# A change to a kernel

A Trainium2 kernel in raw Bass. Each change is traced through the code before it is run; then its result is given, and at the end why.

## The inputs

From the reference program:

~~~python
D_MODEL = 1024
BATCH = 1
SEQ = 256
DEPTH = 1
ATTN_HEADS = 8
HEAD_DIM = 64
ATTN_WIDTH = ATTN_HEADS * HEAD_DIM
Q_BLOCK = 128
POOL_WINDOWS = (2, 4, 8, 16)
POOL_GROUPS = len(POOL_WINDOWS)
POOL_WIDTH = D_MODEL - ATTN_WIDTH
POOL_GROUP_DIM = POOL_WIDTH // POOL_GROUPS
IN_WIDTH = 3 * ATTN_WIDTH + ATTN_HEADS + POOL_WIDTH
N_EXPERT_GROUPS = 4
EXPERTS_PER_GROUP = 8
TOP_K_EXPERT = 2
D_EXPERT = 256
N_MOD = 6
EPS = 1e-6
NEG_INF = -1e30
FGATE_BIAS_INIT = 3.0
CHUNK = 64
SB_HEADS = 8
SB_HEAD_DIM = 64
SB_WIDTH = SB_HEADS * SB_HEAD_DIM
HG_HEADS = 4
HG_HEAD_DIM = 128
HG_WIDTH = HG_HEADS * HG_HEAD_DIM
N_BRANCH = 2
D_FF = 4 * D_MODEL
IN_COLS = 3 * SB_WIDTH + 4 * HG_WIDTH + N_BRANCH * D_MODEL
_drawn_inputs = setup_inputs
def setup_inputs(seed=0):
    out = dict(first_inputs(seed))
    for name, value in second_inputs(seed + 1).items():
        if name != "x":
            out[name + "_2"] = value
    return out
def setup_inputs(seed=0):
    import zlib
    import numpy as np
    out = dict(_drawn_inputs(seed))
    spreads = {}
    factors = {'norm_mix_g': 6.121,
     'norm_ffn_g': 4.22,
     'b_fgate': 47.405,
     'b_router_group': 8.0,
     'b_router_expert': 8.0,
     'b_gate_2': 6.14,
     'lb_logits_2': 3.237,
     'hg_norm_g_2': 3.585}
    for name, (base, spread) in spreads.items():
        noise = np.random.default_rng([zlib.crc32(name.encode()), seed]).standard_normal(out[name].shape)
        drawn = base * np.exp(spread * noise) if base else spread * noise
        out[name] = __import__('jax').numpy.asarray(drawn.astype(out[name].dtype))
    for name, factor in factors.items():
        out[name] = (out[name] * factor).astype(out[name].dtype)
    return out
~~~

## The kernel

This version passes the check below. Parts that the changes do not touch are left out, as marked.

~~~python
import concourse.bass as bass
from concourse import mybir
from contextlib import ExitStack, contextmanager
# ... lines 4 to 16 stand in the diff
    p = np.arange(128)[:, None]
    f = np.arange(128)[None, :]
# ... lines 19 to 22 left out
    t["o32"] = np.full((128, 128), 1.0 / 32)
    t["ones"] = np.ones((128, 128))
# ... lines 25 to 33 stand in the diff
    for l in range(7):
        h = 1 << l
# ... lines 36 to 38 left out
    return np.ascontiguousarray(np.concatenate([np.asarray(t[n], np.float32) for n, _ in CONSTS], 1))
# ... lines 40 to 51 left out
        self.sem, self.n = sem, 0
# ... lines 53 to 57 left out
    def last(self):
        return self.sem, self.n
class Uncounted:
    def then_inc(self, sem, n):
        return self
# ... lines 63 to 76 left out
def flat(x):
    return x.rearrange("p a b -> p (a b)")
def build(nc, a, out):
    fp, fr, i32 = mybir.dt.float32, mybir.dt.float32r, mybir.dt.int32
    ACT, ALU, AX = mybir.ActivationFunctionType, mybir.AluOpType, mybir.AxisListType
    root = ExitStack()
    with root:
        def tensors(ctx):
            return lambda name, shape, dt=fp: ctx.enter_context(nc.sbuf_tensor(name, shape, dt))
# ... lines 86 to 93 stand in the diff
        wlo = [tensors(halves)(f"wlo{i}", [128, 2048], fr) for i in range(NS)]
        halves.close()
        raw += [sb(f"raw{NR + i}", [128, 2048]) for i in range(2 * NS)]
        cst = sb("cst", [128, NCONST])
        C, o_ = {}, 0
        for name, n in CONSTS:
            C[name] = cst[:, o_:o_ + n]
            o_ += n
# ... lines 102 to 109 stand in the diff
        cact = sb("cact", [128, 8])
        gcol = sb("gcol", [128, 4, 8])
# ... lines 112 to 114 left out
        ss = sb("ss", [128, 2])
        rs = sb("rs", [128, 2])
# ... lines 117 to 123 stand in the diff
        xn = t1("xn", [128, 2, 1024])
        bfg = t1("bfg", [128, 8])
# ... lines 126 to 144 left out
        acc = [t1(f"acc{i}", [128, 512]) for i in range(3)]
# ... lines 146 to 148 left out
        t2 = tensors(p2)
        big = t2("big", [128, 2, 32])
        OH = [t2(f"OH{i}", [128, 2, 32]) for i in range(2)]
        MK = t2("MK", [128, 2, 32])
        RK = t2("RK", [128, 2, 32])
        CN = t2("CN", [128, 32])
        r4 = [t2(f"r4{i}", [128, 2, 4]) for i in range(2)]
        r8 = [t2(f"r8{i}", [128, 2, 8]) for i in range(4)]
        r2 = [t2(f"r2{i}", [128, 2]) for i in range(6)]
        flagf = t2("flagf", [128, 1])
        RL = t2("RL", [128, 2, 36])
        ym = t2("ym", [128, 2, 1024])
# ... lines 161 to 163 left out
        t2a = tensors(p2a)
        WR = t2a("WR", [128, 8, 36])
        RB = t2a("RB", [128, 36])
        G = [t2a(f"G{i}", [128, 8, 256]) for i in range(2)]
        aT = [XT[:, i, :] for i in range(2)]
# ... lines 169 to 183 stand in the diff
        AT1 = XT[:, 0:2, 128:192]
        WT1 = ym[0:64, 1, 256:512]
# ... lines 186 to 190 left out
        Y = flat(gates[:, :, :]).rearrange("p (k t d) -> p k t d", k=2, t=2)
        xn2 = ta("xn2", [128, 2, 1024])
# ... lines 193 to 231 left out
        pieces = []
# ... lines 233 to 241 left out
        pieces += ada_block(4) + ada_block(5)
        pieces += [("w", w_out, b, k) for k in (1, 0) for b in range(2)]
# ... lines 244 to 254 stand in the diff
        for b in range(2):
            pieces += [("w", a["w_o_hg_2"], b, 0)]
# ... lines 257 to 266 left out
        split_no = {}
        for i in range(NP):
# ... lines 269 to 280 stand in the diff
            slot.append(k)
            in_slot[k] = i
        def low_on_pool(i):
            j = split_no[i]
# ... lines 285 to 297 stand in the diff
        steps = []
        def counter(name):
            steps.append(Steps(sem(name)))
# ... lines 301 to 305 left out
        moe_pe, moe_act, moe_dve = counter("moe_pe"), counter("moe_act"), counter("moe_dve")
        rt_dve = counter("rt_dve")
        x_pe, x_act, x_dve = counter("x_pe"), counter("x_act"), counter("x_dve")
        hyb_pe, hyb_act, hyb_dve, hyb_pool = counter("hyb_pe"), counter("hyb_act"), counter("hyb_dve"), counter("hyb_pool")
        ff_pe, ff_act, ff_dve = counter("ff_pe"), counter("ff_act"), counter("ff_dve")
        counting = [True]
        def at(name):
            if counting[0]:
                return Steps.count.get(name, (hi_made.sem, 1))
            return Steps.count[name]
        def landed(i):
# ... lines 317 to 324 stand in the diff
            def __init__(self, ids):
                self.ids, self.k = ids, 0
            def take(self, e, name):
                k = self.ids[self.k % len(self.ids)]
                self.k += 1
                if k in holder:
                    e.wait_ge(*at(("read", holder[k])))
                holder[k] = name
                bank_of[name] = k
                return ps[k]
        def bank(name):
            return ps[bank_of.get(name, 0)]
        def mm(e, o, l, r, start, stop):
            return e.matmul(o, l, r, start=start, stop=stop, skip_group_check=True)
# ... lines 339 to 342 left out
        def turn(e, o, x, p=128):
            return e.transpose(o, x, C["ident"][0:p, 0:p])
        def b3(x, n):
            return x.rearrange("p (a b) -> p a b", b=1).broadcast_to([128, x.shape[1], n])
        def row2(x):
            return x.rearrange("p (a b) -> p a b", a=1).broadcast_to([128, 2, x.shape[1]])
        def sp_load(e, upto):
            while cur["sp"] < min(upto, NP):
                i = cur["sp"]
                cur["sp"] += 1
                kind, w, b, k = pieces[i]
                r = ring[slot[i]]
                if earlier[i] is not None:
# ... lines 356 to 362 stand in the diff
        def sp_small(e, name, dst, src):
            e.dma_start(dst, src).then_inc(small[name], 16)
        def act_pieces(e, upto):
            while cur["act"] < upto:
                i = cur["act"]
                cur["act"] += 1
                kind, w, b, k = pieces[i]
# ... lines 370 to 400 left out
        def dve_pieces(e, upto):
            while cur["dve"] < upto:
                i = cur["dve"]
                cur["dve"] += 1
                kind, w, b, k = pieces[i]
                r = ring[slot[i]]
                if kind == "w" and not low_on_pool(i):
                    low_part(e, i, lo_dve)
                if kind == "ada" and k == 1 and b not in (0, 4):
                    dve_ada(e, b - 1)
# ... lines 411 to 416 left out
                e.tensor_tensor(d, d, p[:, :], ALU.add).then_inc(*mix_dve(("read", ("ada", b)), ("mod", b)))
# ... lines 418 to 438 left out
        def pe_ada(e, banks, b):
# ... lines 440 to 443 left out
            if b in (4, 5, 10, 11):
                mm(e, p[:, :], C["o32"], s[:, :], True, True).then_inc(*mix_pe(("ada_sum", b), ("accread", b)))
            else:
                for q in range(3):
# ... lines 448 to 456 stand in the diff
            e.activation(rs[:, t:t + 1], rs[:, t:t + 1], ACT.Exp, scale=-0.5).then_inc(*steps_((name, "rs", t)))
        def dve_scale(e, t, dst, steps_, name):
            e.wait_ge(*at((name, "rs", t)))
            e.tensor_scalar(dst[:, t, :], X[:, t, :], rs[:, t:t + 1], None, ALU.mult).then_inc(*steps_((name, "xn", t)))
# ... lines 461 to 468 left out
        def dve_columns(e, acols, bcols, steps_, name, parts=True):
# ... lines 470 to 486 left out
            e.tensor_tensor(XL[:, sl, :], XT[:, sl, :], XH[:, sl, :], ALU.subtract).then_inc(*steps_((name, "ready", q)))
# ... lines 488 to 492 left out
        def feature_major(e, banks, j, xname, steps_, name, between=None):
# ... lines 494 to 508 left out
        def token_major(e, banks, j, xname, steps_, name, between=None):
# ... lines 510 to 643 left out
            e.tensor_scalar(FF[:, :, 24:32], pf, -1.0, None, ALU.mult).then_inc(*mix_dve(("read", "cum"), "FF"))
# ... lines 645 to 685 left out
                    e.tensor_tensor(d, p[:, :], GTM[:, cs], ALU.mult).then_inc(*mix_dve(("read", ("mixed_out", t, b))))
# ... lines 687 to 707 left out
            e.tensor_copy(pT[b][:, :], p[:, 0:384]).then_inc(*mix_dve(("read", ("pt", h)), ("pT", h)))
# ... lines 709 to 827 left out
        def pe_mix_part(e, b, t, kb, j, first):
# ... lines 829 to 831 left out
            for c in range(4):
                e.wait_ge(*at(("cat", 4 * kb + c)))
                w = slice(512 * c, 512 * c + 512)
                i = mm3(e, ps[4 + 2 * b + t][:, :], (XH[:, 4 * kb + c, x], XL[:, 4 * kb + c, x]), (h[:, w], l[:, w]),
# ... lines 836 to 857 stand in the diff
                act_stat(e, t, at(("x1", t, 1)), moe_act, "n2")
# ... lines 859 to 864 left out
            e.activation(r4[1][:, :, :], r4[1][:, :, :], ACT.Exp).then_inc(*moe_act("lg_exp"))
            e.wait_ge(*at("ev_diff"))
            e.activation(r2[4][:, :], r2[4][:, :], ACT.Exp).then_inc(*moe_act("ev_exp"))
# ... lines 868 to 891 stand in the diff
            if g >= 2:
                e.wait_ge(*at(("gu", 2 * (g - 2) + 1)))
            for c in (2 * q, 2 * q + 1):
                e.activation(G[g % 2][:, c, :], p[:, 256 * (c % 2):256 * (c % 2) + 256], ACT.Identity, bias=BF[:, c:c + 1],
                             scale=AF[:, c:c + 1]).then_inc(*moe_act(*[("read", ("g", g, q)), ("G", g, q)] if c % 2 else []))
# ... lines 897 to 900 left out
        def dve_moe(e):
# ... lines 902 to 913 left out
            e.tensor_tensor(XNL[:, :, :], ym[:, :, :], XNH[:, :, :], ALU.subtract).then_inc(*rt_dve("xnl"))
# ... lines 915 to 922 stand in the diff
                    e.wait_ge(*at(("act_turned", y - 1)))
# ... lines 924 to 934 stand in the diff
                        e.wait_ge(*at(("act_turned", y - 2)))
# ... lines 936 to 943 stand in the diff
                e.wait_ge(*step.last())
                e.tensor_reduce(mx_[:, :], src, AX.X, ALU.max).then_inc(*step())
                e.wait_ge(*step.last())
                e.tensor_tensor(hot[:, :, :], src, b3(mx_[:, :], n), ALU.is_equal).then_inc(*step())
                e.wait_ge(*step.last())
                e.tensor_tensor(hot[:, :, :], hot[:, :, :], row2(C["desc"][:, 8 - n:8]), ALU.mult).then_inc(*step())
# ... lines 950 to 983 left out
            e.tensor_copy(CN[:, :], p[:, 64:96]).then_inc(*step(("read", "rank")))
# ... lines 985 to 990 left out
            e.tensor_tensor(r2[4][:, :], r2[2][:, :], r2[1][:, :], ALU.subtract).then_inc(*step("ev_diff"))
        def dve_pick(e, g):
            if g >= 2:
# ... lines 994 to 1017 stand in the diff
            e.tensor_reduce(r2[3][:, :], r4[1][:, :, :], AX.X, ALU.add).then_inc(*step())
            e.wait_ge(*step.last())
            e.reciprocal(r2[3][:, :], r2[3][:, :]).then_inc(*step())
            e.wait_ge(*at("ev_exp"))
            e.tensor_scalar(r2[0][:, :], r2[4][:, :], 1.0, None, ALU.add).then_inc(*step())
            e.wait_ge(*step.last())
            e.reciprocal(r2[0][:, :], r2[0][:, :]).then_inc(*step())
            e.wait_ge(*step.last())
            e.tensor_tensor(wgt[:, 0, :], r2[0][:, :], r2[3][:, :], ALU.mult).then_inc(*step())
            e.wait_ge(*step.last())
            e.tensor_tensor(wgt[:, 1, :], wgt[:, 0, :], r2[4][:, :], ALU.mult).then_inc(*step())
            e.wait_ge(*step.last())
# ... lines 1030 to 1038 stand in the diff
            pe_ada(e, banks, 11)
            p = banks.take(e, "route")
            e.wait_ge(*loaded("wr"))
            for c in range(8):
                e.wait_ge(*at(("n2", "T", c // 2)))
# ... lines 1044 to 1050 stand in the diff
            mm(e, p[:, 32:64], C["su"], MK[:, 1, :], False, True)
# ... lines 1052 to 1086 stand in the diff
            e.wait_ge(*at("xnh"))
            e.wait_ge(*at("xnl"))
            for c in (2 * q, 2 * q + 1):
                o = p[:, 256 * (c % 2):256 * (c % 2) + 256]
                cs = slice(128 * c, 128 * c + 128)
                mm(e, o, XNH[:, 0, cs], SS[g % 2][:, 0, :], True, False)
                mm(e, o, XNH[:, 1, cs], SS[g % 2][:, 1, :], False, False)
                mm(e, o, XNL[:, 0, cs], SS[g % 2][:, 0, :], False, False)
# ... lines 1095 to 1119 stand in the diff
            e.sem_clear(x_go[name])
        def overflow(e, name, body, steps_):
# ... lines 1122 to 1134 left out
        def sp_overflow(e):
            e.wait_ge(*at("flag"))
            f = e.value_load(flag[0:1, 0:1], min_val=0, max_val=1)
            with e.If(f > 0):
                for r_ in range(NE + 1):
                    e.wait_ge(x_met, len(x_go))
                    e.sem_clear(x_met)
                    for s_ in (x_pe.sem, x_act.sem, x_dve.sem, x_landed):
                        e.sem_clear(s_)
# ... lines 1144 to 1157 stand in the diff
                    e.tensor_scalar(W1[:, t, :], C["iota1"], M1[:, t, 0:1], OH[0][:, t, 0:1], ALU.is_equal, ALU.mult).then_inc(
                        *x_dve(("x", "picked", r)))
                e.wait_ge(*at(("x", "gathered", r)))
# ... lines 1161 to 1163 left out
                e.wait_ge(*at(("x", "silu", r)))
                e.tensor_tensor(A1, S1, ps[1][0:64, 256:512].rearrange("p (a b) -> p a b", a=4), ALU.mult).then_inc(
                    *x_dve(("x", "act", r)))
# ... lines 1167 to 1185 stand in the diff
                e.tensor_copy(x_[:, :, 0:31], RK[:, :, 0:31]).then_inc(*x_dve())
                e.wait_ge(*x_dve.last())
# ... lines 1188 to 1191 left out
        def pe_extra(e):
            for r in ROUNDS:
                e.wait_ge(*at(("x", "picked", r)))
                for c in range(8):
                    o, cs = ps[0][:, 64 * c:64 * c + 64], slice(128 * c, 128 * c + 128)
                    mm(e, o, XNH[:, 0, cs], XS[:, 0, :], True, False)
                    mm(e, o, XNH[:, 1, cs], XS[:, 1, :], False, False)
                    mm(e, o, XNL[:, 0, cs], XS[:, 0, :], False, False)
# ... lines 1200 to 1248 stand in the diff
            pool_pieces(e, 148)
            pool_decays(e, 2)
# ... lines 1251 to 1253 left out
        def pool_decays(e, hd):
# ... lines 1255 to 1277 left out
            e.tensor_scalar(e7[:, 1, :], bc[:, 1, :], -1.0, T[1], ALU.mult, ALU.add).then_inc(*hyb_pool())
            e.wait_ge(*hyb_pool.last())
            e.tensor_scalar(e7[:, 0, :], e6[:, 0, :], T[1], None, ALU.add).then_inc(*hyb_pool(("decays", hd)))
# ... lines 1281 to 1292 stand in the diff
                e.wait_ge(*at(("s2", t)))
                e.activation(rq[:, t:t + 1], sq2[:, t:t + 1], ACT.Ln, bias=C["eps"], scale=1.0 / D).then_inc(*hyb_act())
                e.wait_ge(*hyb_act.last())
                e.activation(rq[:, t:t + 1], rq[:, t:t + 1], ACT.Exp, scale=-0.5).then_inc(*hyb_act(("rq", t)))
            act_high(e, hyb_act, "n3")
            e.wait_ge(*at("lb_less"))
            e.activation(lb[:, :], lb[:, :], ACT.Exp).then_inc(*hyb_act("lb_exp"))
            act_pieces(e, 136)
# ... lines 1301 to 1406 left out
        def act_gate(e, base, q):
# ... lines 1408 to 1413 left out
            for n in (2 * q, 2 * q + 1):
                o = 256 * (n % 2)
                e.activation(gates[:, base + n, :], bank(("gate", base, q))[:, o:o + 256], ACT.Identity,
                             bias=nbg[:, base + n:base + n + 1]).then_inc(
                    *hyb_act(*[("read", ("gate", base, q))] if n % 2 else []))
        def act_sigmoids(e, o):
# ... lines 1420 to 1422 left out
            e.activation(g, g, ACT.Sigmoid).then_inc(*hyb_act(("sig", o)))
            e.preload_act_table_set("natural_log_exp_and_others")
        SB_PIECES = [154, 154, 154, 156, 156, 158, 158, 159, 159, 160, 160]
# ... lines 1426 to 1449 stand in the diff
                e.tensor_scalar(xn2[:, t, :], Y[:, 1, t, :], q_, None, ALU.mult).then_inc(*hyb_dve(("n3", "xn", t)))
            dve_columns(e, gcol[:, 2, :], None, hyb_dve, "n3")
            for t in range(2):
                e.tensor_scalar(X[:, t, :], Y[:, 1, t, :], rs[:, t:t + 1], None, ALU.mult).then_inc(*hyb_dve(("x_kept", t)))
            e.wait_ge(*loaded("lb"))
# ... lines 1455 to 1488 left out
                e.tensor_tensor_scan(tmpA[:, 256 * h:256 * h + 256], C["reset"], hgb[:, h, :], 0.0, ALU.mult, ALU.add).then_inc(
                    *hyb_dve("b"))
# ... lines 1491 to 1535 left out
                    e.tensor_tensor(d, d, row2(C["st01"]), ALU.mult).then_inc(*hyb_dve(("z_soft", i)))
# ... lines 1537 to 1836 left out
        for engine in (tensor_engine, scalar_engine, vector_engine, pool_engine, sync_engine):
# ... lines 1838 to 1859 left out
    gu = _np.concatenate([x["w_expert_gate"][0], x["w_expert_up"][0]], -1).reshape(32, 8, 128, 512)
    dn = x["w_expert_down"][0].reshape(32, 2, 128, 1024)
    w_exp = _np.concatenate([gu.transpose(0, 2, 1, 3).reshape(32, 128, 4096),
                             dn.transpose(0, 2, 1, 3).reshape(32, 128, 2048)], -1)
# ... lines 1864 to 1905 left out
~~~

## The check

Each version is built for the chip and then run in the instruction-level simulator with its race detector on. The run must end, and the outputs must be finite and agree with the reference within bounds. A version can fail by a data race, a semaphore race, a deadlock, NaN or inf, wrong values, a read of memory that it has not written, or a refusal by the build. The simulator fills memory that was never written with NaN and refuses most reads of bytes that still belong to an earlier tile. The race detector takes semaphore waits and drains, with what follows from them, as order. Queue order serves between TensorE's matmuls and transposes, except in the row-tile case below; on another engine it does not order a compute instruction's write after an earlier compute instruction's read, whatever the distance. It also counts as data races, when nothing orders them, two engines on one PSUM bank and 32-partition quadrant, reads included; two matmuls from different row tiles of one tiling mode into one bank and quadrant; and two Pool instructions in which different Q7 cores both read or both write the same 16 partitions, the cores being counted from each operand's start partition. A wait on an engine's compute instruction covers its earlier compute instructions. Most reads of SBUF or PSUM bytes last written under another tensor's name are refused, padding included.

## Change 1, to the kernel above

~~~diff
--- before.py
+++ after.py
@@ -4,13 +4,12 @@
 import numpy as np
 D = 1024
 NE = 32
-CAP = 64
-LIM = 64
-PASSES = 256 // LIM
+LIM = 32
+MORE = 64
 NR = 5
 NS = 4
 CONSTS = [("ident", 128), ("o32", 128), ("eps", 1), ("su", 128), ("ui", 128), ("ones", 128), ("neg", 256), ("negst", 128),
-          ("iota1", 64), ("desc", 8), ("eid", 32), ("maskA", 8), ("hgm", 1024), ("reset", 256), ("st01", 128)]
+          ("iota1", 64), ("desc", 8), ("maskA", 8), ("hgm", 1024), ("reset", 256), ("st01", 128)]
 NCONST = sum(n for _, n in CONSTS)
 NFIRST = 257
 def const_table():
@@ -25,9 +24,8 @@
     t["neg"] = np.concatenate([np.zeros((128, 128)), np.where(f <= p, 0.0, -1e30)], 1)
     t["negst"] = np.where(p < f, 0.0, -1e30)
     t["st01"] = (p < f)
-    t["iota1"] = np.broadcast_to(np.where(np.arange(64) < LIM, np.arange(1, 65), -1000), (128, 64))
+    t["iota1"] = np.broadcast_to(np.arange(1, 65), (128, 64))
     t["desc"] = np.broadcast_to(np.arange(8, 0, -1), (128, 8))
-    t["eid"] = np.broadcast_to(np.arange(32) * CAP, (128, 32))
     t["maskA"] = (p % 8 == np.arange(8)[None, :]) & (p < 16)
     t["eps"] = np.full((128, 1), 1e-6)
     m = [p == f]
@@ -86,8 +84,8 @@
         def sem(name):
             return root.enter_context(nc.semaphore(name))
         sb = tensors(root)
-        ps = [root.enter_context(nc.psum_tensor(f"ps{i}", [128, 512], fp)) for i in range(8)]
-        ydram = nc.dram_tensor("y_scratch", [NE * CAP, D], fp, kind="Internal").ap()
+        psum = root.enter_context(nc.psum_tensor("psum", [128, 4096], fp))
+        ps = [psum[:, 512 * i:512 * i + 512] for i in range(8)]
         raw = [sb(f"raw{i}", [128, 2048]) for i in range(NR)]
         halves = ExitStack()
         whi = [tensors(halves)(f"whi{i}", [128, 2048], fr) for i in range(NS)]
@@ -102,8 +100,14 @@
         X = sb("X", [128, 2, 1024])
         GT = sb("GT", [128, 2048])
         GTM, GTF = GT[:, 0:1024], GT[:, 1024:2048]
-        XH = sb("XH", [128, 8, 256], fr)
-        XL = sb("XL", [128, 8, 256], fr)
+        both = ExitStack()
+        XH = tensors(both)("XH", [128, 8, 256], fr)
+        XL = tensors(both)("XL", [128, 8, 256], fr)
+        both.close()
+        overlay = ExitStack()
+        XWG = tensors(overlay)("XWG", [128, 4096])
+        overlay.close()
+        raw += [sb(f"raw{NR + 2 * NS + i}", [128, 2048]) for i in range(2)]
         XT = sb("XT", [128, 8, 256])
         cc = sb("cc", [128, 8])
         ce = sb("ce", [128, 8])
@@ -117,7 +121,6 @@
         rq = sb("rq", [128, 2])
         sq2 = sb("sq2", [128, 2])
         flag = sb("flag", [1, 1], i32)
-        idx = sb("idx", [128, 2, 2], i32)
         wgt = sb("wgt", [128, 2, 2])
         p1 = ExitStack()
         t1 = tensors(p1)
@@ -169,15 +172,15 @@
         sa = [XT[:, 4 + i, :] for i in range(2)]
         ac = [XT[:, 6 + i, :] for i in range(2)]
         SS = [t2a(f"SS{i}", [128, 2, 256], fr) for i in range(2)]
+        SW = t2a("SW", [128, 2, 256])
+        WT = [t2a(f"WT{i}", [128, 256]) for i in range(2)]
         AF, BF = acol[:, 1, :], mcol[:, 2, :]
         lg, le = RL[:, :, 0:4], RL[:, :, 4:36]
-        inside = [r8[0][:, :, 0], r8[0][:, :, 1]]
         p2a.close()
-        XW = t2("XW", [128, 6144])
+        XWD = raw[NR + 2 * NS - 1]
         XS = t2("XS", [128, 2, 64], fr)
         W1 = ym[:, 1, 0:128].rearrange("p (a b) -> p a b", a=2)
         M1 = ym[:, 1, 128:192].rearrange("p (a b) -> p a b", a=2)
-        T1 = ym[:, 1, 512:1024]
         Y1 = ym[0:64, 0, :]
         S1 = XT[0:64, 0:4, 64:128]
         A1 = XT[0:64, 4:8, 64:128]
@@ -244,11 +247,11 @@
         for b in range(6, 12):
             pieces += ada_block(b)
         E0 = len(pieces)
-        for y in range(NE // 2 + 1):
-            if y < NE // 2:
-                pieces += [("exp", a["w_exp"], 2 * y + s, k) for k in range(2) for s in range(2)]
+        for y in range(NE // 4 + 1):
+            if y < NE // 4:
+                pieces += [("exp", a["w_exp"], 4 * y + s, k) for k in range(2) for s in range(4)]
             if y:
-                pieces += [("exp", a["w_exp"], 2 * y - 2 + s, 2) for s in range(2)]
+                pieces += [("exp", a["w_exp"], 4 * y - 4 + s, 2) for s in range(4)]
         E1 = len(pieces)
         for b in [3, 5, 6, 4, 0, 1, 2, 7, 8, 9, 10]:
             pieces += [("w", a["w_in_2"], b, k) for k in range(2)]
@@ -269,12 +272,12 @@
             if pieces[i][0] == "w":
                 split_no[i] = len(split_no)
         ring = [r[:, :] for r in raw]
+        turns = [(E0 + k) % NR for k in range(NR)] + [NR + k + NS * h for k in range(NS) for h in range(2)] + [13, 14]
         slot, use, earlier, in_slot, last_exp = [], [], [], {}, {}
         for i in range(NP):
             k = i % NR
             if pieces[i][0] == "exp":
-                k = (i - E0) % len(ring)
-                k = (E0 + k) % NR if k < NR else k
+                k = turns[(i - E0) % 15 if i < E1 - 6 else i - E1 + 13]
                 last_exp[k] = i
             earlier.append(in_slot.get(k))
             use.append(1 + slot.count(k))
@@ -285,13 +288,11 @@
             if i < E0:
                 return j in (3, 5) or j >= 7
             if i < E1 + 20:
-                return i == E1 + 4
+                return i in (E1, E1 + 1, E1 + 4)
             return j % 3 == 0
         raw_landed = [sem(f"raw_landed{i}") for i in range(len(ring))]
         small = {n: sem(f"ld_{n}") for n in ("c", "first", "cst", "badc", "g", "x", "wf", "bfg", "bands", "pw", "psc", "gtm", "gtf",
                                              "fin", "wr", "rb", "lb", "bg", "hng", "fg")}
-        y_stored = [sem(f"y_stored{i}") for i in range(2)]
-        y_gathered = [sem(f"y_gathered{i}") for i in range(4)]
         out_stored = [sem(f"out_stored{i}") for i in range(2)]
         x_landed, x_met = sem("x_landed"), sem("x_met")
         x_go = {n: sem(f"x_go_{n}") for n in ("pe", "act", "dve", "pool")}
@@ -317,8 +318,6 @@
             return raw_landed[slot[i]], 16 * use[i]
         def loaded(name):
             return small[name], 16
-        def gathered(t, i):
-            return y_gathered[2 * t + i], 16
         cur = {}
         bank_of, holder = {}, {}
         class Banks:
@@ -356,7 +355,7 @@
                     e.wait_ge(*at(("freed", earlier[i])))
                 if kind == "exp":
                     if slot[i] >= NR:
-                        e.wait_ge(*at(("wread", 8 + (slot[i] - NR) % NS)))
+                        e.wait_ge(*at(("wread", 8 + (slot[i] - NR) % NS if slot[i] < NR + 2 * NS else 11)))
                     e.dma_start(r, w[b, :, 2048 * k:2048 * k + 2048]).then_inc(raw_landed[slot[i]], 16)
                 else:
                     e.dma_start(r, w[b, k, :, :]).then_inc(raw_landed[slot[i]], 16)
@@ -448,9 +447,9 @@
                     mm(e, p[:, q:q + 1], s[:, 128 * q:128 * q + 128], C["o32"][:, 0:1], q == 0, False)
                 mm(e, p[:, 3:4], s[:, 384:512], C["o32"][:, 0:1], False, True).then_inc(
                     *mix_pe(("ada_sum", b), ("accread", b)))
-        def act_stat(e, t, ready, steps_, name):
+        def act_stat(e, t, ready, steps_, name, src=None):
             e.wait_ge(*ready)
-            e.activation(flat(XT[:, 4 * t:4 * t + 4, :]), X[:, t, :], ACT.Square, accum_out=ss[:, t:t + 1]).then_inc(*steps_())
+            e.activation(flat(XT[:, 4 * t:4 * t + 4, :]), X[:, t, :] if src is None else src, ACT.Square, accum_out=ss[:, t:t + 1]).then_inc(*steps_())
             e.wait_ge(*steps_.last())
             e.activation(rs[:, t:t + 1], ss[:, t:t + 1], ACT.Ln, bias=C["eps"], scale=1.0 / D).then_inc(*steps_())
             e.wait_ge(*steps_.last())
@@ -836,22 +835,15 @@
                         first and c == 0, not first and c == 3)
             return i
         X1 = [("x1", t, b) for t in range(2) for b in range(2)] + [("wread", 11)]
-        NY = NE // 2
+        NQ = NE // 4
         xi = {(pieces[i][2], pieces[i][3]): i for i in range(E0, E1)}
-        def y_kept(y):
-            return y_stored[y % 2], 16 * (y // 2 + 1)
         def sp_moe(e):
             for n in X1:
                 e.wait_ge(*at(n))
-            sp_small(e, "fin", GTM, a["norm_final_g"].rearrange("(a n) -> a n", a=1).broadcast_to([128, 1024]))
             sp_small(e, "wr", WR[:, :, :], a["w_router"])
             sp_small(e, "rb", RB[:, :], a["b_router"][0:1, :].broadcast_to([128, 36]))
-            for y in range(NY + 1):
-                sp_load(e, E1 + 2 if y == NY else min(E0 + 4 + 6 * (y + 2), E1))
-                if y:
-                    e.wait_ge(*at(("y", y - 1, 0)))
-                    e.wait_ge(*at(("y", y - 1, 1)))
-                    e.dma_start(ydram[128 * (y - 1):128 * y, :], ym[:, (y - 1) % 2, :]).then_inc(y_stored[(y - 1) % 2], 16)
+            sp_small(e, "fin", GTM, a["norm_final_g"].rearrange("(a n) -> a n", a=1).broadcast_to([128, 1024]))
+            sp_load(e, E1 + NR)
         def act_moe(e):
             for t in range(2):
                 e.wait_ge(*at(("p_turned", 7)))
@@ -868,24 +860,20 @@
             e.preload_act_table(ACT.Silu)
             for q in range(4):
                 act_gather(e, 0, q)
-            for y in range(NY + 1):
-                if y < NY:
-                    b, p = y % 2, bank(("gu", y))
-                    e.wait_ge(*at(("gu", y)))
-                    if y >= 2:
-                        e.wait_ge(*at(("act", y - 2)))
-                    e.activation(sa[b], p[:, 0:256], ACT.Silu).then_inc(*moe_act(("silu", y)))
-                    if y // 2 + 1 < NE // 4:
-                        for q in range(2):
-                            act_gather(e, y // 2 + 1, 2 * (y % 2) + q)
-                if y:
-                    y_out(e, e.activation, y - 1, 0, moe_act, ACT.Copy)
+            for y in range(NQ):
+                e.wait_ge(*at(("w_turned", y)))
+                if y >= 2:
+                    e.wait_ge(*at(("combined", y - 2)))
+                e.activation(WT[y % 2][:, :], bank(("w", y))[:, 0:256], ACT.Copy).then_inc(*moe_act(("read", ("w", y)), ("WT", y)))
+                b, p = y % 2, bank(("gu", y))
+                e.wait_ge(*at(("gu", y)))
+                if y >= 2:
+                    e.wait_ge(*at(("act", y - 2)))
+                e.activation(sa[b], p[:, 0:256], ACT.Silu).then_inc(*moe_act(("silu", y)))
+                if y // 2 + 1 < NE // 8:
+                    for q in range(2):
+                        act_gather(e, y // 2 + 1, 2 * (y % 2) + q)
             act_pieces(e, E1 + 2)
-        def y_out(e, op, y, n, steps_, *how):
-            d = ym[:, y % 2, 512 * n:512 * n + 512]
-            e.wait_ge(*at(("down", y, n)))
-            e.wait_ge(*(y_kept(y - 2) if y >= 2 else at("xnl")))
-            op(d, bank(("d", y, n))[:, :], *how).then_inc(*steps_(("read", ("d", y, n)), ("y", y, n)))
         def act_gather(e, g, q):
             p = bank(("g", g, q))
             e.wait_ge(*at(("gathered", g, q)))
@@ -915,8 +903,10 @@
             dve_route(e)
             dve_pick(e, 0)
             dve_pick(e, 1)
-            for y in range(NY + 1):
-                if y and y % 2 == 0 and y // 2 + 1 < NE // 4:
+            dve_weights(e)
+            dve_spread(e, 0)
+            for y in range(NQ + 1):
+                if y and y % 2 == 0 and y // 2 + 1 < NE // 8:
                     dve_pick(e, y // 2 + 1)
                 if y:
                     b = (y - 1) % 2
@@ -924,11 +914,9 @@
                     if y >= 3:
                         e.wait_ge(*at(("down", y - 3, 1)))
                     e.tensor_copy(aT[b], bank(("t", y - 1))[:, 0:256]).then_inc(*moe_dve(("read", ("t", y - 1)), ("a", y - 1)))
-                if y in (3, 4):
-                    dve_slots(e, y - 3)
-                if y == 5:
-                    dve_weights(e)
-                if y < NY:
+                if y % 2 and y // 2 + 1 < NE // 8:
+                    dve_spread(e, y // 2 + 1)
+                if y < NQ:
                     b = y % 2
                     e.wait_ge(*at(("silu", y)))
                     if y >= 2:
@@ -936,8 +924,12 @@
                     e.tensor_tensor(ac[b], sa[b], bank(("gu", y))[:, 256:512], ALU.mult).then_inc(
                         *moe_dve(("read", ("gu", y)), ("act", y)))
                 if y:
-                    y_out(e, e.tensor_copy, y - 1, 1, moe_dve)
-            dve_pieces(e, E1 + 2)
+                    for n in range(2):
+                        cs = slice(512 * n, 512 * n + 512)
+                        e.wait_ge(*at(("down", y - 1, n)))
+                        e.wait_ge(*at(("combined", y - 3) if y >= 3 else "xnl"))
+                        e.tensor_tensor(ym[:, (y - 1) % 2, cs], bank(("d", y - 1, n))[:, :], GTF[:, cs], ALU.mult).then_inc(
+                            *moe_dve(("read", ("d", y - 1, n)), ("y", y - 1, n)))
         def dve_route(e):
             step = rt_dve
             def first_max(src, n, mx_, hot):
@@ -994,24 +986,19 @@
                 e.wait_ge(*at(("gathered", g - 2, 3)))
             e.wait_ge(*at("places"))
             for t in range(2):
-                e.tensor_tensor(SS[g % 2][:, t, :].rearrange("p (a b) -> p a b", a=4),
-                                C["iota1"].rearrange("p (a b) -> p a b", a=1).broadcast_to([128, 4, 64]),
-                                b3(MK[:, t, 4 * g:4 * g + 4], 64), ALU.is_equal).then_inc(
+                e.tensor_tensor(SS[g % 2][:, t, :].rearrange("p (a b) -> p a b", a=8),
+                                C["iota1"][:, 0:LIM].rearrange("p (a b) -> p a b", a=1).broadcast_to([128, 8, LIM]),
+                                b3(MK[:, t, 8 * g:8 * g + 8], LIM), ALU.is_equal).then_inc(
                     *moe_dve(*[("picked", g)] if t else []))
-        def dve_slots(e, i):
-            step = rt_dve
-            e.tensor_tensor(big[:, :, :], RK[:, :, :], OH[i][:, :, :], ALU.mult).then_inc(*step())
-            e.wait_ge(*step.last())
-            e.tensor_reduce(r2[3][:, :], big[:, :, :], AX.X, ALU.add).then_inc(*step())
-            e.wait_ge(*step.last())
-            e.tensor_scalar(inside[i], r2[3][:, :], float(LIM), None, ALU.is_lt).then_inc(*step())
-            e.wait_ge(*step.last())
-            e.tensor_scalar(r2[3][:, :], r2[3][:, :], LIM - 1.0, None, ALU.min).then_inc(*step())
-            e.tensor_tensor(big[:, :, :], OH[i][:, :, :], row2(C["eid"]), ALU.mult).then_inc(*step())
-            e.wait_ge(*step.last())
-            e.tensor_reduce(r2[5][:, :], big[:, :, :], AX.X, ALU.add).then_inc(*step())
-            e.wait_ge(*step.last())
-            e.tensor_tensor(idx[:, i, :], r2[3][:, :], r2[5][:, :], ALU.add).then_inc(*step(("idx", i)))
+        def dve_spread(e, g):
+            e.wait_ge(*at(("picked", g)))
+            e.wait_ge(*at("weights"))
+            if g:
+                e.wait_ge(*at(("w_turned", 2 * g - 1)))
+            for t in range(2):
+                e.tensor_tensor(SW[:, t, :].rearrange("p (a b) -> p a b", a=8),
+                                SS[g % 2][:, t, :].rearrange("p (a b) -> p a b", a=8),
+                                b3(OH[0][:, t, 8 * g:8 * g + 8], LIM), ALU.mult).then_inc(*moe_dve(*[("spread", g)] if t else []))
         def dve_weights(e):
             step = rt_dve
             e.wait_ge(*at("lg_exp"))
@@ -1030,9 +1017,7 @@
             for i in range(2):
                 e.tensor_tensor(OH[i][:, :, :], OH[i][:, :, :], b3(wgt[:, i, :], 32), ALU.mult).then_inc(*step())
             e.wait_ge(*step.last())
-            e.tensor_tensor(OH[0][:, :, :], OH[0][:, :, :], OH[1][:, :, :], ALU.add).then_inc(*step())
-            for i in range(2):
-                e.tensor_tensor(wgt[:, i, :], wgt[:, i, :], inside[i], ALU.mult).then_inc(*step("weights"))
+            e.tensor_tensor(OH[0][:, :, :], OH[0][:, :, :], OH[1][:, :, :], ALU.add).then_inc(*step("weights"))
         def pe_moe(e, banks):
             for q in range(4):
                 pe_turn(e, banks, ym, q, moe_pe, "n2")
@@ -1044,7 +1029,14 @@
                 for t in range(2):
                     i = mm(e, p[:, 36 * t:36 * t + 36], XT[:, c, 128 * t:128 * t + 128], WR[:, c, :], c + t == 0, c == 7)
             i.then_inc(*moe_pe("routed"))
-            p = banks.take(e, "rank")
+            for k in range(4, 8):
+                if k in holder:
+                    e.wait_ge(*at(("read", holder[k])))
+            for t in range(2):
+                for n in range(2):
+                    mm(e, ps[4 + 2 * t + n], C["ident"], X[:, t, 512 * n:512 * n + 512], True, False)
+                    holder[4 + 2 * t + n] = ("acc", t)
+            p = Banks([0]).take(e, "rank")
             e.wait_ge(*at("mask"))
             mm(e, p[:, 0:32], C["su"], MK[:, 0, :], True, True)
             mm(e, p[:, 32:64], C["ones"], MK[:, 0, :], True, False)
@@ -1052,35 +1044,53 @@
             mm(e, p[:, 64:96], C["ones"], MK[:, 0, :], True, False)
             mm(e, p[:, 64:96], C["ones"], MK[:, 1, :], False, True).then_inc(*moe_pe("ranked"))
             e.wait_ge(*at("ev_diff"))
-            gb, ub, tb, db = Banks([0, 1]), Banks([2, 3]), Banks([4]), Banks([5, 6, 7])
+            gb, ub, db, tb = Banks([0, 2]), Banks([1]), Banks([2, 0]), Banks([3])
             for q in range(4):
                 pe_gather(e, gb, 0, q)
-            for y in range(NY + 1):
-                if y < NY:
+            gb = db
+            for y in range(NQ + 1):
+                if y < NQ:
                     p = pe_gate_up(e, ub.take(e, ("gu", y)), y, 0)
                 if y:
                     b, p_ = (y - 1) % 2, tb.take(e, ("t", y - 1))
                     e.wait_ge(*at(("act", y - 1)))
                     turn(e, p_[:, 0:128], ac[b][:, 0:128])
                     turn(e, p_[:, 128:256], ac[b][:, 128:256]).then_inc(*moe_pe(("act_turned", y - 1)))
-                if y < NY:
+                if y < NQ:
+                    p_ = tb.take(e, ("w", y))
+                    e.wait_ge(*at(("spread", y // 2)))
+                    for t in range(2):
+                        i = turn(e, p_[:, 128 * t:128 * t + 128], SW[:, t, 128 * (y % 2):128 * (y % 2) + 128])
+                    i.then_inc(*moe_pe(("w_turned", y)))
+                if y >= 2:
+                    pe_combine(e, y - 2)
+                if y < NQ:
                     pe_gate_up(e, p, y, 1)
-                    if y // 2 + 1 < NE // 4:
+                    if y // 2 + 1 < NE // 8:
                         for q in range(2):
                             pe_gather(e, gb, y // 2 + 1, 2 * (y % 2) + q)
                 if y:
-                    b, i = (y - 1) % 2, [xi[(2 * y - 2 + s, 2)] for s in range(2)]
-                    e.wait_ge(*landed(i[0]))
-                    e.wait_ge(*landed(i[1]))
+                    b, i = (y - 1) % 2, [xi[(4 * y - 4 + s, 2)] for s in range(4)]
+                    for s in range(4):
+                        e.wait_ge(*landed(i[s]))
                     e.wait_ge(*at(("a", y - 1)))
                     for n in range(2):
                         p_ = db.take(e, ("d", y - 1, n))
                         for f in range(2):
-                            for s in range(2):
+                            for s in range(4):
                                 w = slice(1024 * f + 512 * n, 1024 * f + 512 * n + 512)
-                                x = mm(e, p_[64 * s:64 * s + 64, :], aT[b][:, 128 * f + 64 * s:128 * f + 64 * s + 64],
+                                x = mm(e, p_[32 * s:32 * s + 32, :], aT[b][:, 128 * f + 32 * s:128 * f + 32 * s + 32],
                                        ring[slot[i[s]]][:, w], f == 0, f == 1)
-                        x.then_inc(*moe_pe(("down", y - 1, n), *[("freed", i[0]), ("freed", i[1])] if n else []))
+                        x.then_inc(*moe_pe(("down", y - 1, n), *[("freed", i[s]) for s in range(4)] if n else []))
+            pe_combine(e, NQ - 1)
+        def pe_combine(e, y):
+            e.wait_ge(*at(("WT", y)))
+            for n in range(2):
+                e.wait_ge(*at(("y", y, n)))
+                for t in range(2):
+                    x = mm(e, ps[4 + 2 * t + n], WT[y % 2][:, 128 * t:128 * t + 128], ym[:, y % 2, 512 * n:512 * n + 512],
+                           False, y == NQ - 1)
+            x.then_inc(*moe_pe(("combined", y)))
         def pe_gather(e, gb, g, q):
             p = gb.take(e, ("g", g, q))
             e.wait_ge(*at(("picked", g)))
@@ -1095,25 +1105,23 @@
                 i = mm(e, o, XNL[:, 1, cs], SS[g % 2][:, 1, :], False, True)
             i.then_inc(*moe_pe(("gathered", g, q)))
         def pe_gate_up(e, p, y, half):
-            g, i = y // 2, [xi[(2 * y + s, half)] for s in range(2)]
-            e.wait_ge(*landed(i[0]))
-            e.wait_ge(*landed(i[1]))
+            g, i = y // 2, [xi[(4 * y + s, half)] for s in range(4)]
+            for s in range(4):
+                e.wait_ge(*landed(i[s]))
             for c in range(4 * half, 4 * half + 4):
                 if y % 2 == 0:
                     e.wait_ge(*at(("G", g, c // 2)))
-                for s in range(2):
-                    xs = slice(128 * (y % 2) + 64 * s, 128 * (y % 2) + 64 * s + 64)
-                    x = mm(e, p[64 * s:64 * s + 64, :], G[g % 2][:, c, xs], ring[slot[i[s]]][:, 512 * (c % 4):512 * (c % 4) + 512],
+                for s in range(4):
+                    xs = slice(128 * (y % 2) + 32 * s, 128 * (y % 2) + 32 * s + 32)
+                    x = mm(e, p[32 * s:32 * s + 32, :], G[g % 2][:, c, xs], ring[slot[i[s]]][:, 512 * (c % 4):512 * (c % 4) + 512],
                            c == 0, c == 7)
-            x.then_inc(*moe_pe(("freed", i[0]), ("freed", i[1]), *[("gu", y)] if half else []))
+            x.then_inc(*moe_pe(*[("freed", i[s]) for s in range(4)], *[("gu", y)] if half else []))
             return p
-        MOE_END = [("read", ("gu", NY - 1)), ("read", ("t", NY - 1)), ("read", ("g", NE // 4 - 1, 3)), ("down", NY - 1, 1),
-                   ("read", ("d", NY - 1, 0)), ("read", ("d", NY - 1, 1)), "weights"]
+        MOE_END = [("read", ("gu", NQ - 1)), ("read", ("t", NQ - 1)), ("read", ("w", NQ - 1)), ("read", ("g", NE // 8 - 1, 3)),
+                   ("combined", NQ - 1), ("read", ("d", NQ - 1, 0)), ("read", ("d", NQ - 1, 1)), "weights"]
         def moe_ended(e):
             for n in MOE_END:
                 e.wait_ge(*at(n))
-            for y in (NY - 2, NY - 1):
-                e.wait_ge(*y_kept(y))
         def meet(e, name):
             e.sem_inc(x_met, 1)
             e.wait_ge(x_go[name], 1)
@@ -1144,14 +1152,15 @@
                     for s_ in x_go.values():
                         e.sem_inc(s_, 1)
                     if r_ < NE:
-                        e.dma_start(XW[:, :], a["w_exp"][r_, :, :]).then_inc(x_landed, 16)
+                        e.dma_start(XWG[:, :], a["w_exp"][r_, :, 0:4096]).then_inc(x_landed, 16)
+                        e.dma_start(XWD[:, :], a["w_exp"][r_, :, 4096:6144]).then_inc(x_landed, 16)
             e.end_ifs()
-        ROUNDS = range(1, PASSES)
+        ROUNDS = range((256 - LIM + MORE - 1) // MORE)
         def dve_extra(e):
             for r in ROUNDS:
-                if r > 1:
+                if r:
                     e.wait_ge(*at(("x", "added", r - 1)))
-                e.tensor_scalar(M1[:, :, 0:1], MK[:, :, 0:1], -float(LIM * r), None, ALU.add).then_inc(*x_dve())
+                e.tensor_scalar(M1[:, :, 0:1], MK[:, :, 0:1], -float(LIM + MORE * r), None, ALU.add).then_inc(*x_dve())
                 e.wait_ge(*x_dve.last())
                 for t in range(2):
                     e.tensor_scalar(XS[:, t, :], C["iota1"], M1[:, t, 0:1], None, ALU.is_equal).then_inc(*x_dve())
@@ -1167,19 +1176,12 @@
                 e.wait_ge(*at(("x", "turned", r)))
                 for i in range(4):
                     e.tensor_copy(AT1[64 * (i % 2):64 * (i % 2) + 64, i // 2, :], ps[2][0:64, 64 * i:64 * i + 64]).then_inc(*x_dve())
-                e.tensor_copy(WT1, ps[3][0:64, 0:256]).then_inc(*x_dve(("x", "A", r)))
+                e.tensor_copy(WT1, ps[2][0:64, 256:512]).then_inc(*x_dve(("x", "A", r)))
                 for n in range(2):
                     e.wait_ge(*at(("x", "down", r, n)))
-                    e.tensor_copy(Y1[:, 512 * n:512 * n + 512], ps[4][0:64, :]).then_inc(*x_dve(("x", "y", r, n)))
-                for t in range(2):
-                    for n in range(2):
-                        cs = slice(512 * n, 512 * n + 512)
-                        e.wait_ge(*at(("x", "spread", r, t, n)))
-                        e.tensor_tensor(T1, ps[5][:, :], GTF[:, cs], ALU.mult).then_inc(*x_dve())
-                        e.wait_ge(*x_dve.last())
-                        e.tensor_tensor(X[:, t, cs], X[:, t, cs], T1, ALU.add).then_inc(
-                            *x_dve(("x", "added", r, t, n), *[("x", "added", r)] if t and n else []))
-            e.wait_ge(*x_dve.last())
+                    cs = slice(512 * n, 512 * n + 512)
+                    e.tensor_tensor(Y1[:, cs], ps[3][0:64, :], GTF[0:64, cs], ALU.mult).then_inc(*x_dve(("x", "y", r, n)))
+            e.wait_ge(*at(("x", "added", ROUNDS[-1])))
             for x_ in (MK, OH[0]):
                 e.tensor_copy(RK[:, :, 0:31], x_[:, :, 1:32]).then_inc(*x_dve())
                 e.wait_ge(*x_dve.last())
@@ -1200,49 +1202,38 @@
                     i = mm(e, o, XNL[:, 1, cs], XS[:, 1, :], False, True)
                 i.then_inc(*x_pe(("x", "gathered", r)))
                 e.wait_ge(*at(("x", "G", r)))
-                e.wait_ge(x_landed, 16)
+                e.wait_ge(x_landed, 32)
                 for c in range(8):
-                    i = mm(e, ps[1][0:64, :], XT[:, c, 0:64], XW[:, 512 * c:512 * c + 512], c == 0, c == 7)
+                    i = mm(e, ps[1][0:64, :], XT[:, c, 0:64], XWG[:, 512 * c:512 * c + 512], c == 0, c == 7)
                 i.then_inc(*x_pe(("x", "gu", r)))
                 e.wait_ge(*at(("x", "act", r)))
                 for i in range(4):
                     turn(e, ps[2][0:64, 64 * i:64 * i + 64], A1[:, i, :], 64)
-                turn(e, ps[3][0:64, 0:128], W1[:, 0, :])
-                turn(e, ps[3][0:64, 128:256], W1[:, 1, :]).then_inc(*x_pe(("x", "turned", r)))
+                turn(e, ps[2][0:64, 256:384], W1[:, 0, :])
+                turn(e, ps[2][0:64, 384:512], W1[:, 1, :]).then_inc(*x_pe(("x", "turned", r)))
                 e.wait_ge(*at(("x", "A", r)))
                 for n in range(2):
                     if n:
                         e.wait_ge(*at(("x", "y", r, 0)))
                     for f in range(2):
-                        i = mm(e, ps[4][0:64, :], AT1[:, f, :], XW[:, 4096 + 1024 * f + 512 * n:4096 + 1024 * f + 512 * n + 512],
+                        i = mm(e, ps[3][0:64, :], AT1[:, f, :], XWD[:, 1024 * f + 512 * n:1024 * f + 512 * n + 512],
                                f == 0, f == 1)
                     i.then_inc(*x_pe(("x", "down", r, n)))
                 e.wait_ge(*at(("x", "y", r, 1)))
                 for t in range(2):
                     for n in range(2):
-                        if t or n:
-                            e.wait_ge(*at(("x", "added", r, t - (1 - n), 1 - n) if not n else ("x", "added", r, t, 0)))
-                        mm(e, ps[5][:, :], WT1[:, 128 * t:128 * t + 128], Y1[:, 512 * n:512 * n + 512], True, True).then_inc(
-                            *x_pe(("x", "spread", r, t, n)))
+                        i = mm(e, ps[4 + 2 * t + n], WT1[:, 128 * t:128 * t + 128], Y1[:, 512 * n:512 * n + 512], False, True)
+                i.then_inc(*x_pe(("x", "added", r)))
         def w2(n):
             return split_no[E1] + n
         def sp_hybrid(e):
             moe_ended(e)
-            e.wait_ge(*gathered(1, 1))
-            sp_load(e, E1 + 2 + NR)
-            e.wait_ge(*at(("x_kept", 1)))
             sp_small(e, "lb", lbr[:, :, :], a["lb_cols"])
             sp_small(e, "bg", nbg[:, :], a["b_gate_cols"])
             sp_small(e, "hng", hng[:, :], a["hg_norm_cols"])
             sp_load(e, 164 + NR)
         def pool_hybrid(e):
             moe_ended(e)
-            e.wait_ge(*at(("idx", 0)))
-            e.wait_ge(*at(("idx", 1)))
-            for t in range(2):
-                for i in range(2):
-                    e.indirect_dma_start(Y[:, i, t, :], None, ydram[:, :],
-                                         bass.IndirectOffsetOnAxis(idx[:, i, t:t + 1], 0)).then_inc(y_gathered[2 * t + i], 16)
             pool_pieces(e, 142)
             pool_decays(e, 0)
             pool_decays(e, 1)
@@ -1281,12 +1272,8 @@
         def act_hybrid(e):
             moe_ended(e)
             e.preload_act_table_set("natural_log_exp_and_others")
-            e.wait_ge(*at("weights"))
-            for t in range(2):
-                e.wait_ge(*gathered(t, 0))
-                e.activation(Y[:, 0, t, :], Y[:, 0, t, :], ACT.Copy, scale=wgt[:, 0, t:t + 1]).then_inc(*hyb_act(("y0", t)))
-            for t in range(2):
-                act_stat(e, t, at(("x2", t)), hyb_act, "first")
+            for t in range(2):
+                act_stat(e, t, at(("combined", NQ - 1)), hyb_act, "first", psum[:, 2048 + 1024 * t:3072 + 1024 * t])
                 e.wait_ge(*at(("xg", t)))
                 e.activation(Y[:, 0, t, :], Y[:, 1, t, :], ACT.Square, accum_out=sq2[:, t:t + 1]).then_inc(*hyb_act(("sq2", t)))
             for t in range(2):
@@ -1426,24 +1413,13 @@
         def dve_hybrid(e):
             moe_ended(e)
             for t in range(2):
-                y0, y1, x_ = Y[:, 0, t, :], Y[:, 1, t, :], X[:, t, :]
-                e.wait_ge(*at(("y0", t)))
-                e.wait_ge(*gathered(t, 1))
-                e.scalar_tensor_tensor(out=y0, in0=y1, scalar=wgt[:, 1, t:t + 1], in1=y0, op0=ALU.mult, op1=ALU.add).then_inc(
-                    *hyb_dve())
-                e.wait_ge(*hyb_dve.last())
-                e.wait_ge(*at(("mod", 10)))
-                e.wait_ge(*at(("mod", 11)))
-                e.tensor_tensor(y0, y0, GTF[:, :], ALU.mult).then_inc(*hyb_dve())
-                e.wait_ge(*hyb_dve.last())
-                e.tensor_tensor(x_, x_, y0, ALU.add).then_inc(*hyb_dve(("x2", t)))
-                e.wait_ge(*hyb_dve.last())
                 e.wait_ge(*loaded("fin"))
-                e.tensor_tensor(y1, x_, GTM, ALU.mult).then_inc(*hyb_dve(("xg", t)))
+                e.tensor_tensor(Y[:, 1, t, :], psum[:, 2048 + 1024 * t:3072 + 1024 * t], GTM, ALU.mult).then_inc(*hyb_dve(("xg", t)))
             for t in range(2):
                 r_, q_, s2 = rs[:, t:t + 1], rq[:, t:t + 1], sq2[:, t:t + 1]
                 e.wait_ge(*at(("sq2", t)))
-                e.scalar_tensor_tensor(out=s2, in0=s2, scalar=r_, in1=r_, op0=ALU.mult, op1=ALU.mult).then_inc(*hyb_dve(("s2", t)))
+                e.scalar_tensor_tensor(out=s2, in0=s2, scalar=r_, in1=r_, op0=ALU.mult, op1=ALU.mult).then_inc(
+                    *hyb_dve(("s2", t), ("read", ("acc", t))))
                 e.wait_ge(*at(("rq", t)))
                 e.tensor_tensor(q_, q_, r_, ALU.mult).then_inc(*hyb_dve())
                 e.wait_ge(*hyb_dve.last())
~~~

### Trace

1. Hunks in order.
- Constants: `CAP`, `eid` and `PASSES` go; `LIM` is 32, `MORE` 64, and `iota1` runs plainly 1 to 64.
- PSUM becomes one `psum` [128, 4096]; `ps[i]` are 512-column slices. `ydram` goes.
- `XH`/`XL` are overlaid by `XWG` and by raw13, raw14. `XW` is replaced by `XWG` plus `XWD` = raw[12]. `SW` and `WT` are added, `idx` goes.
- Experts are taken four at a time; `turns` maps 15 slots. `low_on_pool` changes, and the `y_stored`/`y_gathered` semaphores go.
- `act_stat` gains `src`. `sp_moe`, `act_moe` and `dve_moe` are rewritten, with `dve_spread` added.
- `pe_moe` seeds accumulators in banks 4 to 7 and adds `pe_combine`. `MOE_END` changes.
- Overflow runs rounds of 64 and accumulates into banks 4 to 7.
- Hybrid: the gathers go; ACT and DVE read `psum` directly.

2. Ring slots. There are 96 expert pieces. `turns` is five slots of the base ring, then 5, 9, 6, 10, 7, 11, 8, 12, 13, 14. Index 0 goes to turns[0], index 15 reuses it, and index 89 takes turns[14]. Indices 90 to 95 take turns[7..12], last used by 82 to 87. Pieces 80 to 87 are gate/up of y=7, 88 to 91 down of y=6, and 92 to 95 down of y=7. Could 90 wait on something that needs 90? It waits on freed 82, given by `pe_gate_up(7, 0)`, which needs only 80 to 83. Indices 92 to 95 wait on 84 to 87, freed before down(6). No cycle.

3. Overlay. raw13/raw14 wait `("wread", 11)` before the DMA, the last mix part's weights, with `XH`/`XL` the operands of those matmuls. `XWG` is written by the overflow DMA under its own name before PE reads it. Two DMAs raise `x_landed` by 32, and PE waits 32. `XWD` overlies wlo3; the low halves of E1 and E1+1 now go to Pool. This explains the dropped DVE call.

4. Slot arithmetic. y covers four experts times 32 = 128 slots, g covers eight = 256. `SS` compares `iota1[0:32]` with `MK` for 8g to 8g+7. `SW[:, t, 128*(y%2)...]` turned gives [slot, token], so `WT` as lhsT times `ym` [slot, 512] lands tokens on partitions. Overflow rounds: (256-32+63)//64 = 4, covering places 33 to 288, past the required 256.

5. Trips. Trip 0: PE does gate_up(0,0), takes bank 3 for `w`, waits `("spread", 0)` (DVE, after weights), then gate_up(0,1). Trip 1: `t` takes bank 3 after ACT has read `w` 0; `w` 1 waits for DVE's copy of `t` 0. DVE then reaches `dve_spread(1)`, which waits `("w_turned", 1)`, reachable. Trip 4: `pe_combine(2)` needs WT 2 and y(2), which DVE wrote in trip 3; ACT's WT 4 waits combined 2, which PE issues after w_turned 4. Trip 8: down 7, then combine 7. No cycle.

6. DVE writes `SS[0]` in pick(2) after reading it in spread(0). Is that write after read ordered? w_turned 0 waits for spread 0, and DVE has since waited on PE's act_turned and down 0, both later on PE. Ordered. `ym` is rewritten only after combined(y-3), the same half. `GTF` is now read in `dve_moe` without naming mods 10 and 11; the DVE's later own-semaphore waits in routing cover earlier DVE writes, though the exact place of mod 11 is in left-out lines.

7. Accumulators. Banks 4 to 7 are seeded by an identity matmul with start=True, one bank each. Working banks afterwards are 0, 1, 2 and 3 only, and overflow uses 0 to 3. Does any start clear the accumulator bits? The Trainium skill's PSUM page limits the clear to the written bank and quadrants, so later start=False matmuls add. The seed goes through PE, as that page asks.

8. Overflow. `Y1` takes one PSUM operand, `ps[3]`, with `GTF[0:64]` in SBUF: legal. The next round begins with DVE waiting `("x", "added", r-1)`, so `Y1` and `WT1` are free. Bank 2 holds both the A1 and W1 transposes, read by DVE after `turned`, and rewritten only after the next `act`. Closed.

9. Hybrid start. ACT: `moe_ended`, a table preload, then for t=0 `act_stat(e, t, at(("combined", NQ - 1)), hyb_act, "first", psum[:, 2048:3072])`. Its first activation reads banks 4 and 5 on all four quadrants. DVE: `moe_ended`, `e.wait_ge(*loaded("fin"))`, then `tensor_tensor(Y[:, 1, t, :], psum[:, 2048:3072], GTM, ...)`, which reads the same banks and quadrants.

10. Does anything order these reads? The ACT read waits combined 7 only; its wait on `("xg", 0)` comes after `act_stat`. The DVE read waits `MOE_END` and the fin DMA, neither of which follows ACT's Square. DVE's first wait on ACT's hybrid work is `("sq2", t)`, in the second loop. `MOE_END` is common to both, and the overflow meeting also comes before both. The removed `("x2", t)` wait formerly put ACT after DVE, and its source was `X` in SBUF. For t=1 ACT has waited `xg` 0, but DVE may be reading banks 6 and 7 for t=1 when ACT's second Square runs.

11. Would the pair matter, being two reads? The PSUM page of the Trainium skill says ACT and DVE on one bank × quadrant raise the collision, reads against reads included, and return wrong data. The check counts it as well. The suspicion therefore stands, on every schedule, since no happens-before edge exists.

12. Release of the banks is sound: `("read", ("acc", t))` sits on the s2 instruction, which waits `sq2`, after both reads. That protects later matmuls but does not separate the two readers.

13. Weighing: rings, places, accumulation and bank rotation close. The unordered ACT and DVE reads of banks 4/5 and 6/7 at the start of the hybrid part do not close. The forecast is a PSUM bank conflict reported as a data race, with no earlier failure found in the printed lines.

Verdict before the run: it fails with a data race (chance of passing: 7 in 100).

### Result

The version failed with a data race.

~~~text
PsumBankConflict: PSUM bank conflict (core 0): Activation READ(psum) and the earlier DVE READ(psum) both use PSUM bank 4, partitions 0-31, and nothing orders them: the earlier instruction is DVE instruction #240 and engine Activation is only synchronized with DVE instructions through #239.
Prior Instruction I-8035 : DVE TensorTensor wait:S[ld_fin]>=16 out=[dt.float32@gates_set+2048:[[4096, 128], [1, 1024]]] in=[dt.float32@psum_set+2048:[[4096, 128], [1, 1024]], dt.float32@GT_set:[[2048, 128], [1, 1024]]] op=AluOpType.mult  update:S[hyb_dve]++1
Current Instruction I-1491 : ACT Activation wait:S[moe_pe]>=78 out=[dt.float32@XT_set:[[2048, 128], [1, 1024]], dt.float32@ss_set:[[2, 128], [1, 1]]] in=[dt.float32@psum_set+2048:[[4096, 128], [1, 1024]], 0, 1, 0] func=ActivationFunctionType.Square  update:S[hyb_act]++1
~~~

## Trying a fix

Steps 9 and 10 found this. DVE #240 (I-8035) is the t=0 product giving ("xg", 0); ACT's I-1491 is `act_stat`'s Square, waiting only `moe_pe` at 78. Both read bank 4. `act_stat` must wait ("xg", t), which also orders banks 5 to 7.

~~~diff
--- before.py
+++ after.py
@@ -1274,5 +1274,5 @@
             e.preload_act_table_set("natural_log_exp_and_others")
             for t in range(2):
-                act_stat(e, t, at(("combined", NQ - 1)), hyb_act, "first", psum[:, 2048 + 1024 * t:3072 + 1024 * t])
+                act_stat(e, t, at(("xg", t)), hyb_act, "first", psum[:, 2048 + 1024 * t:3072 + 1024 * t])
                 e.wait_ge(*at(("xg", t)))
                 e.activation(Y[:, 0, t, :], Y[:, 1, t, :], ACT.Square, accum_out=sq2[:, t:t + 1]).then_inc(*hyb_act(("sq2", t)))
~~~

DVE's product precedes ACT's Square on each pair of banks; DVE's t=1 read beside ACT's t=0 read uses other banks. ("xg", t) needs only `MOE_END` and the fin load, so no cycle arises, and `moe_ended` still gives ACT combined 7. The s2 release stays behind both reads. The remaining risk is a later fault, such as the small loads in `sp_hybrid` that lost their wait for ("x_kept", 1); their tensors' places are not printed. Chance of passing: 77 in 100.

The patched version passed the check.

The run confirms that a wait on ("xg", t) before each Square of `psum` closes the reported race; nothing else in the check fails, and the patched version was not run on a chip. The patch cures the fault. It gives up ACT starting beside DVE's t = 0 read, but keeps ACT's t = 0 Square beside DVE's t = 1 read. DVE taking t = 1 first, with a wait on ACT before t = 0, would be another place to mend. The later `("xg", t)` wait is now redundant.

## Why change 1 failed

The deciding rule is in the check and on the Trainium skill's PSUM page: two engines on one bank and quadrant must be ordered, reads included. Before the change, ACT's `act_stat` read `X` in SBUF behind `("x2", t)`, so this pair never met in PSUM.

A chip could be harmed: the PSUM page measured ACT and DVE reads colliding, with status 1004 and mostly wrong data. ACT's table preload may delay its read past DVE's, but that is timing and not order; not run.

The trace in hindsight. Steps 9 to 11 decided it: they name the two reads, the missing edge and the read-against-read rule. The unordered t = 1 reads of banks 6 and 7 in step 10 follow from the printed waits but were not reported; the patched version orders them too. The recounts hold: 96 pieces, slots of indices 90 to 95 last used by 82 to 87, 287 // 64 = 4 rounds, places 33 to 288.

Step 6 on `GTF` and the last `("mod", 11)`, and step 10 on where the overflow meeting stands, rest on left-out lines. The patched version leaves the ring, gather, combine and overflow code as it is, and it passed. So the doubts of steps 2 to 8, and the one in the forecast about the small loads in `sp_hybrid`, are settled as far as the check goes, on the code that its run reached, and for the simulator only.

To carry over. When a change makes two engines access one PSUM bank and quadrant, as here where two readers turn from SBUF to PSUM, look for an order between the two accesses, direct or through other waits; a shared wait on the producing matmul does not order the readers.
